# A change to a kernel

A Trainium2 kernel in raw Bass. Each change is traced through the code before it is run; then its result is given, and at the end why.

## The inputs

From the reference program:

~~~python
D_MODEL = 1024
BATCH = 1
SEQ = 512
DEPTH = 2
H_A = 8
NOPE = 64
ROPE_D = 32
V_A = 64
Q_LORA = 256
KV_LORA = 128
W_A = H_A * V_A
H_B = 8
HD_B = 64
W_B = H_B * HD_B
H_C = 8
HD_C = 64
W_C = H_C * HD_C
DECAY_LORA = 64
AAA_LORA = 64
MV_LORA = 32
SHIFT_COLS = 3 * W_C + DECAY_LORA + AAA_LORA
ROPE_THETA = 10000.0
Q_BLOCK = 128
RWKV_DECAY_SCALE = 0.606531
GN_EPS = 64e-5
EPS = 1e-6
NEG_INF = -1e30
IN_SIZES = (Q_LORA, KV_LORA, ROPE_D, W_A,
            W_B, W_B, W_B, H_B, W_B,
            SHIFT_COLS, W_C,
            3 * D_MODEL)
IN_COLS = sum(IN_SIZES)
RWKV_SIZES = (W_C, W_C, W_C, DECAY_LORA, AAA_LORA)
A_WIDTH = 512
A_CONV = 3
B_WIDTH = 512
B_CONV = 31
C_HEADS = 8
C_HEAD_DIM = 64
IDX_HEADS = 8
IDX_DIM = 32
TOPK_MAX = 256
DIFF_HEADS = 4
DIFF_HEAD_DIM = 64
NUM_BUCKETS = 32
MAX_DISTANCE = 128
N_ATTN_HEADS = C_HEADS + DIFF_HEADS
N_GROUPS = 4
EXPERTS_PER_GROUP = 8
N_EXPERTS = N_GROUPS * EXPERTS_PER_GROUP
TOP_E = 2
D_EXPERT = 512
MOE_BLOCK = 128
def setup_inputs(seed=0):
    out = dict(first_inputs(seed))
    for name, value in second_inputs(seed + 1).items():
        if name != "x":
            out[name + "_2"] = value
    return out
def setup_inputs(seed=0):
    import zlib
    import numpy as np
    out = dict(_drawn_inputs(seed))
    spreads = {}
    factors = {'mla_qa_g': 8.0,
     'mla_kva_g': 8.0,
     'mla_q_g': 8.0,
     'mla_knope_g': 8.0,
     'mla_krope_g': 8.0,
     'fox_q_g': 8.0,
     'fox_k_g': 8.0,
     'rwkv_k_k': 3.587,
     'rwkv_lnx_g': 4.075,
     'rwkv_lnx_b': 4.476,
     'ab_conv_b_bias_2': 8.0,
     'ab_ln_g_2': 14.773,
     'ab_ln_b_2': 64.0,
     'diff_lam_2': 2.983,
     'diff_norm_g_2': 15.286,
     'moe_br_g_2': 64.0,
     'moe_br_e_2': 64.0,
     'rel_bias_2': 3.773,
     'norm_g_2': 2.727,
     'ada_b_2': 3.682}
    for name, (base, spread) in spreads.items():
        noise = np.random.default_rng([zlib.crc32(name.encode()), seed]).standard_normal(out[name].shape)
        drawn = base * np.exp(spread * noise) if base else spread * noise
        out[name] = jnp.asarray(drawn.astype(out[name].dtype))
    for name, factor in factors.items():
        out[name] = (out[name] * factor).astype(out[name].dtype)
    return out
~~~

## The kernel

This version passes the check below. Parts that the changes do not touch are left out, as marked.

~~~python
from contextlib import ExitStack, nullcontext, contextmanager
import numpy as np
import concourse.bass as bass
from concourse import mybir
F32 = mybir.dt.float32
I32 = mybir.dt.int32
ALU = mybir.AluOpType
ACT = mybir.ActivationFunctionType
AX = mybir.AxisListType
P = 128
SEQ = 512
TILES = SEQ // P
D = 1024
DC = D // P
DEPTH = 2
BANK = 512
# ... lines 17 to 21 left out
WC = W // P
# ... lines 23 to 28 left out
CH = 64
NCH = SEQ // CH
SUB = 16
COL = {}
# ... lines 33 to 35 left out
    COL[_name] = _at
# ... lines 37 to 40 left out
        self.sem, self.base, self.total = sem, 0, 0
    def at(self, n):
        return self.sem, self.base + n
    def inc(self, n=1, times=1):
        self.total += n * times
        return self.sem, n
class Chip:
    def __init__(self, nc, ctx):
        self.nc, self.ctx = nc, ctx
        self.free, self.made = [], 0
        self.dirty, self.cleared = [], []
        self.bank = [ctx.enter_context(nc.psum_tensor(f"bank{i}", [P, BANK], F32)) for i in range(8)]
    def name_tables(self, t):
        self.ident, self.causal_add, self.ones, self.head_ones = t["ident"], t["causal_add"], t["ones"], t["head_ones"]
        self.chunk_masks = t["chunk_masks"].rearrange("p (n t) -> p n t", n=4)
        self.sub_lower, self.sub_upper, self.off_sub = t["sub_lower"], t["sub_upper"], t["off_sub"]
        self.before, self.block_starts, self.numbers, self.number = t["before"], t["block_starts"], t["numbers"], t["number"]
# ... lines 58 to 60 left out
    def sb(self, name, shape, dt=F32):
        return self.ctx.enter_context(self.nc.sbuf_tensor(name, shape, dt))
    def new_count(self):
        self.made += 1
        return Count(self.ctx.enter_context(self.nc.semaphore(f"count{self.made}")))
# ... lines 66 to 68 left out
            def _(sp):
                for c in self.dirty:
                    sp.sem_clear(c.sem)
        self.cleared, self.dirty = self.dirty + self.cleared, []
# ... lines 73 to 76 left out
        st = Stage(self, name)
# ... lines 78 to 85 left out
class Stage:
    serial = 0
    def __init__(self, chip, name):
        self.chip, self.name, self.counts = chip, name, []
        Stage.serial += 1
        self.id = Stage.serial
    def sb(self, name, shape, dt=F32):
        return self.ctx.enter_context(self.chip.nc.sbuf_tensor(f"{name}_{self.id}", shape, dt))
    def count(self, name, fresh=False):
# ... lines 95 to 104 left out
    def chain(self, eng, name):
        c, n = self.count(name), [0]
        def link(ins):
            n[0] += 1
            ins.then_inc(*c.inc())
            eng.wait_ge(*c.at(n[0]))
        return link
def gemm(chip, name, loads, jobs, slots=3, stage=None):
# ... lines 113 to 129 left out
        def _(sp):
            for i, load in enumerate(loads):
                if i >= n_slots:
                    sp.wait_ge(*summed.at(last_job[i - n_slots] + 1))
                for n, (dst, src) in enumerate(pieces[i]):
                    sp.dma_start(dst, src).then_inc(*loaded[i % n_slots][n].inc(16))
# ... lines 136 to 155 left out
        def _(act):
            evacuate(act, "act")
        @st.block.vector
        def _(dve):
            evacuate(dve, "dve")
# ... lines 161 to 164 left out
    def fm(self, act_fm, dram, c0, chunks, evac_of, eng="act", after=None):
# ... lines 166 to 184 left out
def over(ap, shape, axis):
    return ap.unsqueeze(axis).to_broadcast(shape)
class Roots:
# ... lines 188 to 194 left out
    def __call__(self, dve, link, ap, ins):
        self.n += 1
        ins.then_inc(*self.asked.inc())
        dve.wait_ge(*self.rooted.at(self.n))
        link(dve.reciprocal(ap, ap))
def group_rms(dve, link, root, out, x, sq, r, n, gain=None):
    shape = list(x.shape)
# ... lines 202 to 209 left out
    shape = [P, TILES, heads, h]
# ... lines 211 to 214 left out
        ins = dve.tensor_tensor(t[i], a, b, ALU.mult)
# ... lines 216 to 218 left out
def norm_to_fm(chip, x, fm, finish, rows=None, normed_tm=None):
    with chip.stage("norm") as st:
# ... lines 221 to 223 left out
        turned, moved = st.count("chunk_transposed"), st.count("chunk_moved")
        root = Roots(st)
        @st.block.scalar
        def _(act):
# ... lines 228 to 230 left out
            for c in range(DC):
                act.wait_ge(*turned.at(c + 1))
                finish(act, fm[:, c, :], chip.bank[c % 4][:, :], c).then_inc(*moved.inc())
        @st.block.vector
        def _(dve):
# ... lines 236 to 238 left out
            for t in range(TILES):
                if rows is None:
                    dve.tensor_scalar(xn[:, t, :], x[:, t, :], ss[:, t:t + 1], None, ALU.mult).then_inc(*normed.inc())
                else:
                    link(dve.scalar_tensor_tensor(xn[:, t, :], x[:, t, :], ss[:, t:t + 1], rows[0], ALU.mult, ALU.mult))
                    dve.tensor_tensor(xn[:, t, :], xn[:, t, :], rows[1], ALU.add).then_inc(*normed.inc())
        @st.block.tensor
        def _(pe):
            pe.wait_ge(*normed.at(TILES))
            for c in range(DC):
# ... lines 249 to 252 left out
                last.then_inc(*turned.inc())
def cols_of(dram, c0, n):
    kc = dram.shape[0] // P
    def load(slot):
        dst = slot[:, 0:kc * n].rearrange("p (k n) -> p k n", k=kc)
        src = dram[:, c0:c0 + n].rearrange("(k p) n -> p k n", p=P)
# ... lines 259 to 276 left out
def copy_to(dst):
    def fn(eng, psum):
        if eng.engine == mybir.EngineType.DVE:
            return eng.tensor_copy(dst, psum)
# ... lines 281 to 287 stand in the diff
        kT = [st.sb(f"kT{i}", [dk, SEQ]) for i in range(2)]
        prob = [st.sb(f"prob{i}", [P, SEQ]) for i in range(4)]
        pT = [st.sb(f"pT{i}", [P, TILES, SEQ]) for i in range(2)]
        nmax, sums = st.sb("nmax", [P, steps]), st.sb("sums", [P, steps])
        if bias is not None:
# ... lines 293 to 295 left out
        turned, qmoved, kmoved = st.count("qk_transposed"), st.count("q_moved"), st.count("k_moved")
# ... lines 297 to 306 left out
        B = chip.bank
        width = [(i + 1) * P if causal else SEQ for i in range(TILES)]
        if bias is not None:
            @st.block.sync
            def _(sp):
                for h in range(heads):
                    if h >= 2:
# ... lines 314 to 319 stand in the diff
                for n, (w, _) in enumerate(side_jobs):
                    if n >= 2:
                        sp.wait_ge(*side_summed.at(n - 1))
                    sp.dma_start(side_w[n % 2][:, :, :], w.rearrange("(k p) n -> p k n", p=P)).then_inc(*side_loaded[n % 2].inc(16))
        @st.block.tensor
        def _(pe):
# ... lines 326 to 334 left out
            def transpose_qk(h):
# ... lines 336 to 341 left out
                last.then_inc(*turned.inc())
# ... lines 343 to 381 left out
        def _(act):
            def move_q(h):
                act.wait_ge(*turned.at(h + 1))
                if h >= 2:
                    act.wait_ge(*scored.at(TILES * (h - 1)))
                act.activation(qT[h % 2][:, :], B[0][0:dk, :], ACT.Copy).then_inc(*qmoved.inc())
            move_q(0)
            for s in range(steps + 2):
# ... lines 390 to 399 left out
                if 0 < s <= steps and s % every == 0 and s // every <= n_side:
                    n = s // every - 1
                    act.wait_ge(*side_summed.at(n + 1))
                    act.activation(side_jobs[n][1], B[7][:, :], ACT.Copy).then_inc(*side_moved.inc())
                if s >= 2:
# ... lines 405 to 409 left out
                    act.activation(pT[h % 2][:, 0:n // P, i * P:(i + 1) * P],
                                   B[4 + s % 2][:, 0:n].rearrange("p (j q) -> p j q", q=P), ACT.Copy).then_inc(*pmoved.inc())
# ... lines 412 to 463 left out
def gate_jobs(fm, w_in, c0, sg):
    return [(w_in[:, c0 + c * P:c0 + (c + 1) * P], sg[:, c, :]) for c in range(DC)]
def merge(chip, sg, o_fm, w_p, merged, first, gate=None):
    work = Work()
    after = None
    if gate is not None:
        h, w_in, c0 = gate
        after = work.fm(h, w_in, c0, DC, lambda c: lambda act, ps: act.activation(sg[:, c, :], ps, ACT.Sigmoid))
    dst = merged if first else sg
# ... lines 473 to 477 left out
            def _(dve):
                dve.tensor_tensor(merged[:, :, :], merged[:, :, :], sg[:, :, :], ALU.add)
def silu_gate(work, fm, dram, c0, gate):
    work.fm(fm, dram, c0, WC, lambda c: lambda act, ps: act.activation(gate[:, c, :], ps, ACT.Silu))
def mla(chip, l, io, par, row, fm, o_fm, sg):
    with ExitStack() as ctx:
        def sb(name, shape):
            return ctx.enter_context(chip.nc.sbuf_tensor(f"mla_{name}_{l}", shape, F32))
        w_in = io["w_in"][l]
# ... lines 487 to 515 left out
                def _(pe):
                    pe.wait_ge(*normed.at(1))
                    for c in range(3):
                        for t in range(TILES):
                            last = pe.transpose(chip.bank[c][:, t * P:(t + 1) * P], low[:, t, c * P:(c + 1) * P], chip.ident)
                        last.then_inc(*turned.inc())
# ... lines 522 to 536 left out
                def pairs_of(t, c):
                    def pairs(w):
                        return [(ckvT[:, 0, t * P:(t + 1) * P], w[:, c * BANK:(c + 1) * BANK])]
                    return pairs
# ... lines 541 to 550 left out
                def _(act):
                    root.serve(act, ss[:, :], QK_A ** -0.5)
                    root.serve(act, ss[:, :])
# ... lines 554 to 564 left out
        attention(chip, "mla_attention", q, k, lambda h, j: v[:, j, h, :], QK_A, head_rows(o_fm), head_rows(gate),
                  side=(fm, gate_jobs(fm, w_in, COL["ga"], sg)))
def fox(chip, l, io, par, row, fm, o_fm, sg):
    DK = HD + 2
    with ExitStack() as ctx:
        def sb(name, shape):
            return ctx.enter_context(chip.nc.sbuf_tensor(f"fox_{name}_{l}", shape, F32))
        w_in = io["w_in"][l]
# ... lines 573 to 577 left out
        with ExitStack() as inner:
            def sbi(name, shape):
                return inner.enter_context(chip.nc.sbuf_tensor(f"fox_{name}_{l}", shape, F32))
# ... lines 581 to 592 left out
            with chip.stage("fox_heads") as st:
                absed, exped, logged = st.count("abs_ready"), st.count("exp_ready"), st.count("log_ready")
                summed, turned = st.count("cumsum_ready"), st.count("cumsum_transposed")
# ... lines 596 to 605 left out
                def _(dve):
# ... lines 607 to 618 left out
                    dve.wait_ge(*turned.at(1))
# ... lines 620 to 625 left out
                def _(pe):
                    pe.wait_ge(*summed.at(1))
                    for t in range(TILES):
                        last = pe.transpose(chip.bank[0][:, t * HEADS:(t + 1) * HEADS], ff[:, 1, t * P:(t + 1) * P],
# ... lines 630 to 636 stand in the diff
    with ExitStack() as ctx:
        def sb(name, shape):
            return ctx.enter_context(nc.sbuf_tensor(f"rwkv_{name}_{l}", shape, F32))
# ... lines 640 to 644 left out
        with ExitStack() as inner:
            def sbi(name, shape):
                return inner.enter_context(nc.sbuf_tensor(f"rwkv_{name}_{l}", shape, F32))
# ... lines 648 to 654 left out
            with chip.stage("rwkv_in") as st:
# ... lines 656 to 679 left out
                def _(act):
                    for n in range(2):
                        act.activation(lead[:, n, 0:1], chip.ident[:, 0:1], ACT.Copy, scale=0.0)
                    for c in range(n_chunks):
# ... lines 684 to 686 left out
                        act.activation(lead[:, c % 2, 1:SEQ + 1], chip.bank[c % 4][:, :], ACT.Copy).then_inc(*moved.inc())
                @st.block.vector
                def _(dve):
                    link = st.chain(dve, "shift_step")
                    diff = st.sb("diff", [P, SEQ])
                    for c in range(n_chunks):
                        dst = r[:, c, :] if c < 4 else k[:, c - 4, :] if c < 8 else vT[:, c - 8, :] if c < 12 else lora
# ... lines 694 to 696 left out
                        ins = dve.scalar_tensor_tensor(dst, diff[:, :], par("mu", c), x[:, 1:SEQ + 1], ALU.mult, ALU.add)
                        ins.then_inc(*freed.inc())
# ... lines 699 to 703 left out
                    def _(dve):
                        dve.tensor_copy(v_first[:, :, :], vT[:, :, :])
# ... lines 706 to 711 left out
                    def _(sp):
                        sp.dma_start(vdown[:, :, :], io["rwkv_v_down"][l - 1].rearrange("(k p) n -> p k n", p=P)
                                     ).then_inc(*vloaded.inc(16))
                        sp.dma_start(vup[:, :], io["rwkv_v_up"][l - 1]).then_inc(*vloaded.inc(16))
# ... lines 716 to 837 left out
            def _(pe):
                pe.wait_ge(*normed.at(1))
                for c in range(WC):
                    for t in range(TILES):
                        last = pe.transpose(chip.bank[c][:, t * P:(t + 1) * P], y[:, t, c * P:(c + 1) * P], chip.ident)
                    last.then_inc(*turned.inc())
            @st.block.scalar
            def _(act):
                root.serve(act, ms[:, 1, :])
                for c in range(WC):
                    act.wait_ge(*turned.at(c + 1))
                    act.activation(ln[:, c, :], chip.bank[c][:, :], ACT.Identity, scale=par("lnx_g", c),
                                   bias=par("lnx_b", c)).then_inc(*scaled.inc())
def rwkv_core(chip, l, left, right, vT, p_end, y):
    nc = chip.nc
    with ExitStack() as ctx:
        def sb(name, shape):
            return ctx.enter_context(nc.sbuf_tensor(f"core_{name}_{l}", shape, F32))
# ... lines 856 to 858 left out
        M, Q, E, X = ([sb(f"{n}{s}", [P, 4, P]) for s in range(2)] for n in ("M", "Q", "E", "X"))
# ... lines 860 to 1027 left out
            def _(pe):
                for n, (products, _) in enumerate(rounds):
                    if n >= 2:
                        pe.wait_ge(*moved.at(n - 1))
                    products(pe, chip.bank[4 * (n % 2):4 * (n % 2) + 4]).then_inc(*done.inc())
            @st.block.vector
            def _(dve):
                link = st.chain(dve, "chunk_step")
                for n, (_, move) in enumerate(rounds):
                    dve.wait_ge(*done.at(n + 1))
                    move(dve, link, chip.bank[4 * (n % 2):4 * (n % 2) + 4]).then_inc(*moved.inc())
# ... lines 1039 to 1045 left out
GROUPS, PER_GROUP = 4, 8
EXPERTS = GROUPS * PER_GROUP
D_EXP = 512
FC = D_EXP // P
SLOTS = 64
ITEMS = 2 * SEQ // SLOTS + EXPERTS + 4
# ... lines 1052 to 1071 left out
            def _(act):
                c = par("c")
                act.activation(cond[:, :, :], over(c, [P, DC, P], 2), ACT.Silu)
# ... lines 1075 to 1096 left out
            def _(dve):
                for n in range(2):
                    s = mod[:, 3 * n + 1, :]
                    dve.scalar_tensor_tensor(s, s, 1.0, gains[:, n, :], ALU.add, ALU.mult)
# ... lines 1101 to 1115 left out
            def _(dve):
                dve.tensor_tensor(x[:, :, :], x[:, :, :], y[:, :, :], ALU.add)
def conv_mixers(chip, io, par, fm, x, gate_row):
    w_in = io["ab_w_in"][0]
    with ExitStack() as ctx:
        def sb(name, shape):
            return ctx.enter_context(chip.nc.sbuf_tensor(f"conv_{name}", shape, F32))
# ... lines 1123 to 1197 left out
        table, before = st.sb("table", [P, 4 * BIAS_HEADS]), st.sb("before", [P, 4 * BIAS_HEADS])
# ... lines 1199 to 1201 left out
        cleared, loaded, ready = st.count("cleared"), st.count("loaded"), st.count("table_ready")
# ... lines 1203 to 1205 left out
        def _(pool):
            pool.memset(table[:, :], 0.0)
            pool.memset(before[:, :], 0.0).then_inc(*cleared.inc())
# ... lines 1209 to 1251 left out
def attn_mixers(chip, io, par, fm, x, gate_row, scratch):
    w_in = io["cd_w_in"][0]
    lambda_init = 0.8 - 0.6 * float(np.exp(-0.3))
    with ExitStack() as ctx:
        def sb(name, shape, dt=F32):
            return ctx.enter_context(chip.nc.sbuf_tensor(f"attn_{name}", shape, dt))
# ... lines 1258 to 1270 left out
        with ExitStack() as outer:
            q, k, v = (outer.enter_context(chip.nc.sbuf_tensor(f"topk_{n}", [P, TILES, HEADS, HD], F32)) for n in "qkv")
            with ExitStack() as inner:
# ... lines 1274 to 1298 left out
                    def _(pe):
                        pe.wait_ge(*loaded.at(64))
                        product(pe, chip.bank[0][:, :], [(wk[:, k, :, :].rearrange("p r n -> p (r n)"), fm[:, k, :]) for k in range(DC)]
                                ).then_inc(*summed.inc())
                    @st.block.scalar
                    def _(act):
                        act.wait_ge(*summed.at(1))
                        act.activation(kiT[:, :], chip.bank[0][:, :], ACT.Copy)
# ... lines 1307 to 1313 left out
                with chip.stage("top_keys") as st:
# ... lines 1315 to 1327 left out
                    def _(act):
                        for n in range(TILES * IDX_HEADS):
                            act.wait_ge(*summed.at(n + 1))
                            if n >= 2:
                                act.wait_ge(*added.at(n - 1))
                            act.activation(rel[n % 2][:, :], chip.bank[n % 4][:, :], ACT.Relu).then_inc(*rectified.inc())
                    @st.block.tensor
                    def _(pe):
                        pe.wait_ge(*rectified.at(TILES * IDX_HEADS))
                    heads_in(("q_c", "k_c", "v_c"), (q, k, v), eng="act", stage=st)
                    @st.block.vector
                    def _(dve):
                        link = st.chain(dve, "top_step")
                        for n in range(TILES * IDX_HEADS):
# ... lines 1342 to 1344 left out
                            dve.scalar_tensor_tensor(masks[:, t, :], rel[n % 2][:, :], wi[:, t, h:h + 1], base, ALU.mult, ALU.add
                                                     ).then_inc(*added.inc())
                            dve.wait_ge(*added.at(n + 1))
# ... lines 1348 to 1356 left out
        with ExitStack() as inner:
            def sbi(name, shape):
                return inner.enter_context(chip.nc.sbuf_tensor(f"diff_{name}", shape, F32))
# ... lines 1360 to 1365 left out
            with chip.stage("diff_out") as st:
# ... lines 1367 to 1372 left out
                def _(sp):
                    sp.dma_start(lam[:, :, :].rearrange("p a d -> p (a d)"), io["diff_lam"].to_broadcast([P, 4 * HD])
                                 ).then_inc(*loaded.inc(16))
                @st.block.scalar
                def _(act):
                    act.wait_ge(*dotted.at(1))
                    act.activation(ex[:, 0:2], ex[:, 0:2], ACT.Exp).then_inc(*exped.inc())
                    for h in range(DIFF_HEADS):
                        root.serve(act, rr[:, h, :], 1.0 - lambda_init)
                @st.block.tensor
                def _(pe):
                    pe.wait_ge(*squared.at(1))
                    for h in range(DIFF_HEADS):
                        pe.matmul(chip.bank[h][:, :], chip.ones, sq[:, h, :], start=True, stop=True).then_inc(*summed.inc())
                @st.block.vector
                def _(dve):
# ... lines 1389 to 1391 left out
                    dve.tensor_reduce(ex[:, 0:2], pr[:, :, :], AX.X, ALU.add).then_inc(*dotted.inc())
# ... lines 1393 to 1399 left out
                    for h in range(DIFF_HEADS):
                        dve.wait_ge(*summed.at(h + 1))
                        root(dve, link, rr[:, h, :], dve.tensor_scalar(rr[:, h, :], chip.bank[h][:, :], 1.0 / DIFF_V, EPS,
                                                                       ALU.mult, ALU.add))
# ... lines 1404 to 1410 stand in the diff
        gemm(chip, "router", [cols_of(io["router_w"][i], 0, n_r)],
             [j[:3] + ("dve",) + j[4:] for j in tm_jobs(0, fm, DC, n_r, 0, n_r, lambda t: copy_to(lg[:, t, :]))])
        with chip.stage("route") as st:
            rb, m = st.sb("rb", [P, n_r]), st.sb("m", [P, 8, TILES])
            a4, g4, t4 = (st.sb(n, [P, TILES, GROUPS]) for n in ("a4", "g4", "t4"))
# ... lines 1416 to 1421 stand in the diff
            @st.block.scalar
            def _(act):
                act.wait_ge(*shifted.at(1))
                act.activation(a4[:, :, :], a4[:, :, :], ACT.Exp).then_inc(*exped.inc())
                act.wait_ge(*shifted.at(2))
                act.activation(m[:, 3, :], m[:, 3, :], ACT.Exp).then_inc(*exped.inc())
            @st.block.vector
            def _(dve):
# ... lines 1430 to 1441 left out
                dve.tensor_tensor(a4[:, :, :], lgg, over(m[:, 0, :], [P, TILES, GROUPS], 2), ALU.subtract).then_inc(*shifted.inc())
# ... lines 1443 to 1446 left out
                for t in range(TILES):
                    link(dve.tensor_tensor(fine[:, t], lg[:, t, GROUPS:n_r].rearrange("p (g e) -> p g e", g=GROUPS),
                                           over(g4[:, t, :], shape[:1] + shape[2:], 2), ALU.mult))
                    link(dve.tensor_reduce(sel[:, t, :], fine[:, t].rearrange("p g e -> p e g"), AX.X, ALU.add))
                first_best(o1[:, :, :], sel[:, :, :], m[:, 2, :], t8[:, :, :], PER_GROUP)
                link(dve.scalar_tensor_tensor(sel[:, :, :], o1[:, :, :], TAKEN, sel[:, :, :], ALU.mult, ALU.add))
                first_best(o2[:, :, :], sel[:, :, :], m[:, 3, :], t8[:, :, :], PER_GROUP)
                dve.tensor_tensor(m[:, 3, :], m[:, 3, :], m[:, 2, :], ALU.subtract).then_inc(*shifted.inc())
# ... lines 1455 to 1479 stand in the diff
        ranked, placed, turned, taken = st.count("ranked"), st.count("placed"), st.count("turned"), st.count("hot_ready")
        tabled = st.count("tables_done")
        B = chip.bank
        @st.block.tensor
        def _(pe):
            for t in range(TILES):
                product(pe, B[0][:, t * E:(t + 1) * E], [(chip.before, routed[:, t, :])] +
                        [(chip.ones, routed[:, u, :]) for u in range(t)])
            product(pe, B[0][:, TILES * E:(TILES + 1) * E], [(chip.ones, routed[:, u, :]) for u in range(TILES)]
                    ).then_inc(*ranked.inc())
# ... lines 1490 to 1502 stand in the diff
            link = st.chain(dve, "plan_step")
            dve.wait_ge(*ranked.at(1))
            total = B[0][:, TILES * E:(TILES + 1) * E]
            link(dve.tensor_tensor(t3[:, :, :], over(total, [P, E, SEQ // SLOTS], 2),
                                   over(chip.block_starts, [P, E, SEQ // SLOTS], 1), ALU.is_gt))
            link(dve.tensor_reduce(blocks[:, :], t3[:, :, :], AX.X, ALU.add))
# ... lines 1509 to 1513 left out
            dve.tensor_tensor(slot[:, :, :], slot[:, :, :], over(blocks[:, :], [P, TILES, E], 1), ALU.add).then_inc(*placed.inc())
            link(dve.tensor_scalar(half[:, :], chip.numbers[0:1, 0:ITEMS], 2.0, None, ALU.mult))
            link(dve.tensor_scalar(half[:, :], half[:, :], last[0:1, E - 1:E], None, ALU.is_lt))
            link(dve.tensor_reduce(row[:, 0:1], half[:, :], AX.X, ALU.add))
            dve.wait_ge(*turned.at(1))
# ... lines 1519 to 1525 stand in the diff
            dve.wait_ge(*tabled.at(1))
# ... lines 1527 to 1543 stand in the diff
            return st.count(name, fresh=True)
        gate_loaded, up_loaded, down_loaded = one("gate_loaded"), one("up_loaded"), one("down_loaded")
# ... lines 1546 to 1566 stand in the diff
                    sp.dma_start(wg[s][:, :, :], expert_of("moe_w_gate", e[s])).then_inc(*gate_loaded.inc(16))
                sp.wait_ge(*up_done.at(p + 1))
                for s in range(2):
                    sp.dma_start(wu[s][:, :, :], expert_of("moe_w_up", e[s])).then_inc(*up_loaded.inc(16))
# ... lines 1571 to 1576 stand in the diff
                pe.sem_inc(c.sem, 1)
            def gather(q):
                pe.wait_ge(*picked.at(q + 1))
                pe.wait_ge(*filled.at(q + 1))
                for k in range(DC):
                    ins = product(pe, B[6 + k // 4][:, (k % 4) * P:(k % 4 + 1) * P],
                                  [(h[:, t, k * P:(k + 1) * P], pick[:, t, :, :].rearrange("p a s -> p (a s)")) for t in range(TILES)])
                ins.then_inc(*gathered.inc())
            def side_by_side(bank, chunks, lhs, weights, cols):
                for k in range(chunks):
                    for s in range(2):
# ... lines 1588 to 1631 stand in the diff
                for n in range(2):
                    ins = act.activation(hs[:, 4 * n:4 * n + 4, :], B[6 + n][:, :].rearrange("p (k n) -> p k n", k=4), ACT.Copy)
                ins.then_inc(*filled.inc())
            fill(0)
# ... lines 1636 to 1704 stand in the diff
        def sb(name, shape):
            return ctx.enter_context(nc.sbuf_tensor(name, shape, F32))
        mod = sb("mod", [P, 6, D])
        params = sb("params2", [P, N_P2])
        scratch = nc.dram_tensor("bias_scratch", [4 * BIAS_HEADS, TILES, P // 4, SEQ], F32, kind="Internal").ap()
# ... lines 1710 to 1715 left out
            def _(sp):
                sp.dma_start(params[:, :], io["params_2"]).then_inc(*loaded.inc(16))
                sp.wait_ge(*loaded.at(16))
        for i in range(DEPTH):
            modulation(chip, i, io, par, mod)
            with nc.sbuf_tensor(f"mixer_fm_{i}", [P, DC, SEQ], F32) as fm:
# ... lines 1722 to 1728 left out
        with chip.stage("final_norm") as st:
# ... lines 1730 to 1733 left out
            def _(sp):
                sp.dma_start(g[:, :], io["norm_rows"][2 * DEPTH:2 * DEPTH + 1, :].to_broadcast([P, D])).then_inc(*loaded.inc(16))
            @st.block.scalar
            def _(act):
                for t in range(TILES):
                    act.activation(sq[:, t, :], x[:, t, :], ACT.Square, accum_out=ss[:, t:t + 1]).then_inc(*squared.inc())
                root.serve(act, ss[:, :])
# ... lines 1741 to 1748 left out
def first_block(chip, io, x, params, rows):
    nc = chip.nc
    with ExitStack() as ctx:
        def sb(name, shape):
            return ctx.enter_context(nc.sbuf_tensor(name, shape, F32))
        fm = sb("fm", [P, DC, SEQ])
# ... lines 1755 to 1757 left out
        for l in range(DEPTH):
# ... lines 1759 to 1767 left out
            with nc.sbuf_tensor(f"merge_gate_{l}", [P, DC, SEQ], F32) as sg:
# ... lines 1769 to 1776 left out
            for c in range(2):
                loads.append(cols_of(io["w_out"][l], c * BANK, BANK))
                def add(t, c=c):
                    dst = x[:, t, c * BANK:(c + 1) * BANK]
# ... lines 1781 to 1791 left out
ROW_AT, N_ROW = {}, 0
# ... lines 1793 to 1820 left out
             ("before", row < col), ("block_starts", np.tile(SLOTS * np.arange(SEQ // SLOTS)[None, :], (P, 1))),
             ("numbers", np.tile(np.arange(max(SLOTS, ITEMS))[None, :], (P, 1))), ("number", i[:, None]),
             ("chunk_keep", keep), ("cos", tok(np.cos(ang))), ("sin", tok(np.sin(ang)))]
    at, where = 0, {}
# ... lines 1825 to 1828 left out
def program(nc, io, out):
    with ExitStack() as ctx:
        chip = Chip(nc, ctx)
# ... lines 1832 to 1835 left out
        rows = chip.sb("rows", [P, N_ROW])
        chip.name_tables({name: consts[:, at:at + n] for name, (at, n) in where.items()})
        with chip.stage("start") as st:
            loaded = st.count("inputs_loaded")
            @st.block.sync
            def _(sp):
                sp.dma_start(x[:, :, :], io["x"].rearrange("o (t p) d -> p (o t) d", p=P)).then_inc(*loaded.inc(16))
                sp.dma_start(consts[:, :], io["shape_consts"]).then_inc(*loaded.inc(16))
# ... lines 1844 to 1849 stand in the diff
            stored = st.count("output_stored")
            @st.block.sync
            def _(sp):
                sp.dma_start(out.rearrange("o (t p) d -> p (o t) d", p=P), x[:, :, :]).then_inc(*stored.inc(16))
                sp.wait_ge(*stored.at(16))
# ... lines 1855 to 1857 left out
def laid_out(inputs):
# ... lines 1859 to 1863 left out
    cols, rows = [], []
# ... lines 1865 to 1898 left out
    io = {k[3:]: nc.dram_tensor(k, v.shape, mybir.dt.from_np(v.dtype), kind="ExternalInput").ap() for k, v in arrays.items()}
# ... lines 1900 to 1903 left out
~~~

## The check

Each version is built for the chip and then run in the instruction-level simulator with its race detector on. The run must end, and the outputs must be finite and agree with the reference within bounds. A version can fail by a data race, a semaphore race, a deadlock, NaN or inf, wrong values, a read of memory that it has not written, or a refusal by the build. The simulator fills memory that was never written with NaN and refuses most reads of bytes that still belong to an earlier tile.

## Change 1, to the kernel above

~~~diff
--- before.py
+++ after.py
@@ -281,7 +281,7 @@
         return eng.activation(dst, psum, ACT.Copy)
     return fn
 def attention(chip, name, q, k, v, dk, out_fm, gate, dv=HD, heads=HEADS, causal=True, scale=1.0, bias=None, masks=None,
-              side=None):
+              side=None, cleared_rows=None):
     steps = heads * TILES
     with chip.stage(name) as st:
         qT = [st.sb(f"qT{i}", [dk, SEQ]) for i in range(2)]
@@ -314,6 +314,15 @@
                         sp.wait_ge(*maxed.at(TILES * (h - 1)))
                     for dst, src in bias(h):
                         sp.dma_start(dst(bias_sb[h % 2]), src).then_inc(*loaded[h % 2].inc(16))
+        if cleared_rows is not None:
+            zero, zeroed, wiped = st.sb("zero", [P, D]), st.count("zero_ready"), chip.new_count()
+            @st.block.gpsimd
+            def _(pool):
+                pool.memset(zero[:, :], 0.0).then_inc(*zeroed.inc())
+                pool.wait_ge(*zeroed.at(1))
+                for n in range(cleared_rows.shape[0] // P):
+                    pool.dma_start(cleared_rows[n * P:(n + 1) * P, :], zero[:, :]).then_inc(*wiped.inc(16))
+                pool.wait_ge(*wiped.at(wiped.total))
         if side:
             @st.block.sync
             def _(sp):
@@ -630,7 +639,7 @@
                                             chip.ident[0:HEADS, 0:HEADS])
                     last.then_inc(*turned.inc())
         attention(chip, "fox_attention", q, k, lambda h, j: v[:, j, h, :], DK, head_rows(o_fm), head_rows(gate),
-                  side=(fm, gate_jobs(fm, w_in, COL["gb"], sg)))
+                  side=(fm, gate_jobs(fm, w_in, COL["gb"], sg)), cleared_rows=chip.expert_rows if l == 0 else None)
 def rwkv(chip, l, io, par, fm, o_fm, v_first):
     nc = chip.nc
     w_in = io["w_in"][l]
@@ -1404,7 +1413,7 @@
                         link(dve.scalar_tensor_tensor(y_fm[:, WC + h, :], maps[:, 2 * h, :], par("diff_norm_g"), rr[:, h, :],
                                                       ALU.mult, ALU.mult))
         add_gated(chip, "attn_out", x, y_fm, io["cd_w_out"][0], gate_row)
-def route(chip, i, io, fm, gates, routed):
+def route(chip, i, io, fm, choice, weight, routed):
     n_r = GROUPS + EXPERTS
     with ExitStack() as ctx:
         lg = ctx.enter_context(chip.nc.sbuf_tensor(f"logits_{i}", [P, TILES, n_r], F32))
@@ -1416,6 +1425,7 @@
             fine, sel = st.sb("fine", [P, TILES, GROUPS, PER_GROUP]), st.sb("sel", [P, TILES, PER_GROUP])
             o1, o2, t8 = (st.sb(n, [P, TILES, PER_GROUP]) for n in ("o1", "o2", "t8"))
             loaded, shifted, exped = st.count("loaded"), st.count("shifted"), st.count("exped")
+            chosen = st.count("choice_placed")
             @st.block.sync
             def _(sp):
                 sp.dma_start(rb[:, :], io["router_b"][i:i + 1, :].to_broadcast([P, n_r])).then_inc(*loaded.inc(16))
@@ -1455,25 +1465,23 @@
                 dve.wait_ge(*exped.at(2))
                 link(dve.tensor_scalar(m[:, 4, :], m[:, 3, :], 1.0, None, ALU.add))
                 link(dve.reciprocal(m[:, 4, :], m[:, 4, :]))
-                link(dve.tensor_tensor(m[:, 4, :], m[:, 4, :], m[:, 1, :], ALU.mult))
-                link(dve.tensor_tensor(m[:, 5, :], m[:, 4, :], m[:, 3, :], ALU.mult))
-                e8 = [P, TILES, PER_GROUP]
-                link(dve.tensor_tensor(t8[:, :, :], o1[:, :, :], o2[:, :, :], ALU.add))
-                link(dve.tensor_tensor(o1[:, :, :], o1[:, :, :], over(m[:, 4, :], e8, 2), ALU.mult))
-                link(dve.tensor_tensor(o2[:, :, :], o2[:, :, :], over(m[:, 5, :], e8, 2), ALU.mult))
-                link(dve.tensor_tensor(o1[:, :, :], o1[:, :, :], o2[:, :, :], ALU.add))
-                for dst, src in ((gates, o1), (routed, t8)):
-                    dv = dst[:, :, :].rearrange("p t (g e) -> p t g e", g=GROUPS)
+                link(dve.tensor_tensor(weight[:, 0, :], m[:, 4, :], m[:, 1, :], ALU.mult))
+                link(dve.tensor_tensor(weight[:, 1, :], weight[:, 0, :], m[:, 3, :], ALU.mult))
+                for n, src in enumerate((o1, o2)):
+                    dv = choice[:, n].rearrange("p t (g e) -> p t g e", g=GROUPS)
                     for t in range(TILES):
-                        link(dve.tensor_tensor(dv[:, t], over(g4[:, t, :], shape[:1] + shape[2:], 2),
-                                               over(src[:, t, :], shape[:1] + shape[2:], 1), ALU.mult))
-def plan(chip, i, gates, routed, slot_of, gate_of, counts):
+                        dve.tensor_tensor(dv[:, t], over(g4[:, t, :], shape[:1] + shape[2:], 2),
+                                          over(src[:, t, :], shape[:1] + shape[2:], 1), ALU.mult).then_inc(*chosen.inc())
+                dve.wait_ge(*chosen.at(2 * TILES))
+                dve.tensor_tensor(routed[:, :, :], choice[:, 0], choice[:, 1], ALU.add)
+def plan(chip, i, choice, routed, slot_of, row_of, counts):
     E = EXPERTS
     with chip.stage("plan") as st:
         slot, t3 = st.sb("slot", [P, TILES, E]), st.sb("t3", [P, E, TILES * 2])
         blocks, first = st.sb("blocks", [P, E]), st.sb("first", [P, E])
         last = st.sb("last", [P, E])
-        slotT, gateT = st.sb("slotT", [E, SEQ]), st.sb("gateT", [E, SEQ])
+        slotT = st.sb("slotT", [E, SEQ])
+        mine, rowf = st.sb("mine", [P, 2 * TILES, E]), st.sb("rowf", [P, 2 * TILES])
         rangeT, hot = st.sb("rangeT", [E, 2]), st.sb("hot", [E, ITEMS])
         row = st.sb("row", [1, 1 + ITEMS])
         half = st.sb("half", [1, ITEMS])
@@ -1490,13 +1498,11 @@
             pe.wait_ge(*placed.at(1))
             for t in range(TILES):
                 pe.transpose(B[1][0:E, t * P:(t + 1) * P], slot[:, t, :], chip.ident)
-                pe.transpose(B[2][0:E, t * P:(t + 1) * P], gates[:, t, :], chip.ident)
             pe.transpose(B[3][0:E, 0:P], first[:, :], chip.ident)
             pe.transpose(B[3][0:E, P:2 * P], last[:, :], chip.ident).then_inc(*turned.inc())
             pe.wait_ge(*taken.at(1))
             for t in range(TILES):
                 pe.matmul(B[4][:, t * ITEMS:(t + 1) * ITEMS], slotT[:, t * P:(t + 1) * P], hot[:, :], start=True, stop=True)
-                pe.matmul(B[5][:, t * ITEMS:(t + 1) * ITEMS], gateT[:, t * P:(t + 1) * P], hot[:, :], start=True, stop=True)
             pe.matmul(B[6][0:1, 0:ITEMS], chip.number[0:E, :], hot[:, :], start=True, stop=True).then_inc(*tabled.inc())
         @st.block.vector
         def _(dve):
@@ -1519,7 +1525,6 @@
             link(dve.tensor_copy(rangeT[:, 0:1], B[3][0:E, 0:1]))
             link(dve.tensor_copy(rangeT[:, 1:2], B[3][0:E, P:P + 1]))
             link(dve.tensor_copy(slotT[:, :], B[1][0:E, :]))
-            link(dve.tensor_copy(gateT[:, :], B[2][0:E, :]))
             link(dve.tensor_scalar(hot[:, :], chip.numbers[0:E, 0:ITEMS], rangeT[:, 0:1], None, ALU.is_ge))
             dve.scalar_tensor_tensor(hot[:, :], chip.numbers[0:E, 0:ITEMS], rangeT[:, 1:2], hot[:, :], ALU.is_lt, ALU.mult
                                      ).then_inc(*taken.inc())
@@ -1527,17 +1532,19 @@
             shape = [P, TILES, ITEMS]
             link(dve.scalar_tensor_tensor(slot_of[:, :, :], over(chip.numbers[:, 0:ITEMS], shape, 1), -float(SLOTS),
                                           B[4][:, 0:TILES * ITEMS].rearrange("p (t j) -> p t j", t=TILES), ALU.mult, ALU.add))
-            link(dve.tensor_copy(gate_of[:, :, :], B[5][:, 0:TILES * ITEMS].rearrange("p (t j) -> p t j", t=TILES)))
+            for n in range(2):
+                link(dve.tensor_tensor(mine[:, n * TILES:(n + 1) * TILES, :], choice[:, n], slot[:, :, :], ALU.mult))
+            link(dve.tensor_reduce(rowf[:, :], mine[:, :, :], AX.X, ALU.add))
+            link(dve.tensor_copy(row_of[:, :], rowf[:, :]))
             link(dve.tensor_copy(row[:, 1:1 + ITEMS], B[6][0:1, 0:ITEMS]))
             link(dve.tensor_copy(counts[:, :], row[:, :]))
-def item_experts(chip, i, io, h, slot_of, gate_of, counts, acc):
+def item_experts(chip, i, io, h, slot_of, counts, gate_row, made):
     B = chip.bank
-    n_spread = TILES * 2
     with chip.stage("items") as st:
         wg, wu = ([st.sb(f"{n}{s}", [P, DC, D_EXP]) for s in range(2)] for n in ("wg", "wu"))
         wd = [st.sb(f"wd{s}", [P, FC, D]) for s in range(2)]
-        pick, spread = st.sb("pick", [P, TILES, 2, SLOTS]), st.sb("spread", [P, TILES, 2, SLOTS])
-        spreadT, y = st.sb("spreadT", [P, SEQ]), st.sb("y", [P, D])
+        pick = st.sb("pick", [P, TILES, 2, SLOTS])
+        y = st.sb("y", [P, D])
         hs = st.sb("hs", [P, DC, P])
         hid, hidT = st.sb("hid", [P, D_EXP]), st.sb("hidT", [P, FC, P])
         def one(name):
@@ -1546,21 +1553,16 @@
         gate_done, up_done, down_done = one("gate_done"), one("up_done"), one("down_done")
         silued, hidden, hturned, hmoved = one("silu"), one("hidden"), one("hidden_turned"), one("hidden_moved")
         picked, gathered, filled = one("picked"), one("gathered"), one("slots_filled")
-        weighed, turned, tmoved = one("spread_ready"), one("spread_turned"), one("spread_moved")
-        yready, spreaded, added, cleared = one("y_ready"), one("spread_product"), one("added"), one("cleared")
+        yready, ystored, yfree, yread = one("y_ready"), one("y_stored"), one("y_free"), one("y_read")
         def pairs_of(eng):
             return eng.value_load(counts[0:1, 0:1], min_val=1, max_val=ITEMS // 2 - 1)
-        @st.block.gpsimd
-        def _(pool):
-            pool.memset(spreadT[:, :], 0.0)
-            pool.memset(y[:, :], 0.0)
-            pool.memset(acc[:, :, :], 0.0).then_inc(*cleared.inc())
         @st.block.sync
         def _(sp):
             def expert_of(name, e):
                 w = io[name].rearrange("l e a n -> (l e) a n")
                 return w[bass.ds(e + i * EXPERTS, 1), :, :].rearrange("o (k p) n -> p (o k) n", p=P)
-            with sp.Fori(0, pairs_of(sp)) as p:
+            n = pairs_of(sp)
+            with sp.Fori(0, n) as p:
                 e = [sp.value_load(counts[0:1, bass.ds(p * 2 + s + 1, 1)], min_val=0, max_val=EXPERTS - 1) for s in range(2)]
                 sp.wait_ge(*gate_done.at(p + 1))
                 for s in range(2):
@@ -1571,6 +1573,14 @@
                 sp.wait_ge(*down_done.at(p + 1))
                 for s in range(2):
                     sp.dma_start(wd[s][:, :, :], expert_of("moe_w_down", e[s])).then_inc(*down_loaded.inc(16))
+        @st.block.gpsimd
+        def _(pool):
+            pool.sem_inc(yfree.sem, 1)
+            with pool.Fori(0, pairs_of(pool)) as p:
+                pool.wait_ge(*yready.at(p + 1))
+                pool.dma_start(made[bass.ds(p * P, P), :], y[:, :]).then_inc(*ystored.inc(16))
+                pool.wait_ge(*ystored.at(16 * p + 16))
+                pool.sem_inc(yfree.sem, 1)
         @st.block.tensor
         def _(pe):
             for c in (gate_done, up_done, down_done):
@@ -1588,44 +1598,27 @@
                         rows = slice(s * SLOTS, (s + 1) * SLOTS)
                         ins = pe.matmul(bank[rows, :], lhs[:, k, rows], weights[s][:, k, cols], start=(k == 0), stop=(k == chunks - 1))
                 return ins
-            def spread_back(p):
-                pe.wait_ge(*tmoved.at(p + 1))
-                pe.wait_ge(*yready.at(p + 1))
-                for n in range(n_spread):
-                    t, d = divmod(n, 2)
-                    pe.wait_ge(*added.at(n_spread * p + n + 1))
-                    pe.matmul(B[4 + n % 2][:, :], spreadT[:, t * P:(t + 1) * P], y[:, d * BANK:(d + 1) * BANK],
-                              start=True, stop=True).then_inc(*spreaded.inc())
-            pe.wait_ge(*cleared.at(1))
             gather(0)
             n = pairs_of(pe)
             with pe.Fori(0, n) as p:
                 pe.wait_ge(*filled.at(p + 2))
-                pe.wait_ge(*yready.at(p + 1))
                 pe.wait_ge(*gate_loaded.at(32 * p + 32))
                 side_by_side(B[0], DC, hs, wg, slice(0, D_EXP)).then_inc(*gate_done.inc())
                 pe.wait_ge(*up_loaded.at(32 * p + 32))
                 side_by_side(B[1], DC, hs, wu, slice(0, D_EXP)).then_inc(*up_done.inc())
-                spread_back(p)
+                gather(p + 1)
                 pe.wait_ge(*hidden.at(p + 1))
                 for f in range(FC):
                     ins = pe.transpose(B[2][:, f * P:(f + 1) * P], hid[:, f * P:(f + 1) * P], chip.ident)
                 ins.then_inc(*hturned.inc())
-                pe.wait_ge(*weighed.at(p + 1))
-                for t in range(TILES):
-                    ins = pe.transpose(B[3][:, t * P:(t + 1) * P], spread[:, t, :, :].rearrange("p a s -> p (a s)"), chip.ident)
-                ins.then_inc(*turned.inc())
                 pe.wait_ge(*hmoved.at(p + 1))
                 pe.wait_ge(*down_loaded.at(32 * p + 32))
+                pe.wait_ge(*yread.at(p + 1))
                 for d in range(2):
-                    ins = side_by_side(B[d], FC, hidT, wd, slice(d * BANK, (d + 1) * BANK))
+                    ins = side_by_side(B[4 + d], FC, hidT, wd, slice(d * BANK, (d + 1) * BANK))
                 ins.then_inc(*down_done.inc())
-                gather(p + 1)
-            spread_back(n)
         @st.block.scalar
         def _(act):
-            act.wait_ge(*cleared.at(1))
-            act.sem_inc(yready.sem, 1)
             act.sem_inc(filled.sem, 1)
             def fill(q):
                 act.wait_ge(*gathered.at(q + 1))
@@ -1636,69 +1629,75 @@
             with act.Fori(0, pairs_of(act)) as p:
                 act.wait_ge(*gate_done.at(p + 2))
                 act.activation(hid[:, :], B[0][:, :], ACT.Silu).then_inc(*silued.inc())
+                act.wait_ge(*up_done.at(p + 2))
+                fill(p + 1)
                 act.wait_ge(*hturned.at(p + 1))
                 act.activation(hidT[:, :, :], B[2][:, :].rearrange("p (f n) -> p f n", f=FC), ACT.Copy).then_inc(*hmoved.inc())
-                act.wait_ge(*down_done.at(p + 2))
-                for n in range(2):
-                    ins = act.activation(y[:, n * BANK:(n + 1) * BANK], B[n][:, :], ACT.Copy)
-                ins.then_inc(*yready.inc())
-                fill(p + 1)
         @st.block.vector
         def _(dve):
-            dve.sem_inc(added.sem, 2)
-            dve.wait_ge(*cleared.at(1))
-            dve.sem_inc(tmoved.sem, 1)
+            dve.sem_inc(yread.sem, 1)
             slots = over(chip.numbers[:, 0:SLOTS], [P, TILES, SLOTS], 1)
             def make_pick(q):
                 for a in range(2):
                     ins = dve.tensor_tensor(pick[:, :, a, :], slots,
                                             slot_of[:, :, bass.ds(q * 2 + a, 1)].to_broadcast([P, TILES, SLOTS]), ALU.is_equal)
                 ins.then_inc(*picked.inc())
-            def add_spread(p):
-                for n in range(n_spread):
-                    t, d = divmod(n, 2)
-                    dve.wait_ge(*spreaded.at(n_spread * p + n + 1))
-                    dst = acc[:, t, d * BANK:(d + 1) * BANK]
-                    dve.tensor_tensor(dst, dst, B[4 + n % 2][:, :], ALU.add).then_inc(*added.inc())
             make_pick(0)
             n = pairs_of(dve)
             with dve.Fori(0, n) as p:
-                dve.wait_ge(*picked.at(p + 1))
-                for a in range(2):
-                    ins = dve.tensor_tensor(spread[:, :, a, :], pick[:, :, a, :],
-                                            gate_of[:, :, bass.ds(p * 2 + a, 1)].to_broadcast([P, TILES, SLOTS]), ALU.mult)
-                ins.then_inc(*weighed.inc())
                 dve.wait_ge(*gathered.at(p + 1))
-                dve.wait_ge(*weighed.at(p + 1))
                 make_pick(p + 1)
                 dve.wait_ge(*silued.at(p + 1))
                 dve.wait_ge(*up_done.at(p + 2))
                 dve.tensor_tensor(hid[:, :], B[1][:, :], hid[:, :], ALU.mult).then_inc(*hidden.inc())
-                add_spread(p)
-                dve.wait_ge(*turned.at(p + 1))
-                dve.tensor_copy(spreadT[:, :], B[3][:, :]).then_inc(*tmoved.inc())
-            add_spread(n)
+                dve.wait_ge(*down_done.at(p + 2))
+                dve.wait_ge(*yfree.at(p + 1))
+                for d in range(2):
+                    cols = slice(d * BANK, (d + 1) * BANK)
+                    ins = dve.tensor_tensor(y[:, cols], B[4 + d][:, :], gate_row[:, cols], ALU.mult)
+                ins.then_inc(*yready.inc())
+                dve.wait_ge(*yready.at(p + 1))
+                dve.sem_inc(yread.sem, 1)
 def experts(chip, i, io, x, norm_rows, gate_row):
     with ExitStack() as ctx:
         def sb(name, shape, dt=F32):
             return ctx.enter_context(chip.nc.sbuf_tensor(f"experts_{name}_{i}", shape, dt))
-        acc, h = sb("acc", [P, TILES, D]), sb("h", [P, TILES, D])
-        slot_of, gate_of = sb("slot_of", [P, TILES, ITEMS]), sb("gate_of", [P, TILES, ITEMS])
-        counts = sb("counts", [1, 1 + ITEMS], I32)
-        with ExitStack() as inner:
-            gates, routed = (inner.enter_context(chip.nc.sbuf_tensor(f"{n}_{i}", [P, TILES, EXPERTS], F32)) for n in ("gates", "routed"))
-            fm = inner.enter_context(chip.nc.sbuf_tensor(f"experts_fm_{i}", [P, DC, SEQ], F32))
-            norm_to_fm(chip, x, fm, plain, norm_rows, h)
-            route(chip, i, io, fm, gates, routed)
-            plan(chip, i, gates, routed, slot_of, gate_of, counts)
-        item_experts(chip, i, io, h, slot_of, gate_of, counts, acc)
+        made = chip.expert_rows
+        weight, row_of = sb("weight", [P, 2, TILES]), sb("row_of", [P, 2 * TILES], I32)
+        with ExitStack() as items:
+            h = items.enter_context(chip.nc.sbuf_tensor(f"experts_h_{i}", [P, TILES, D], F32))
+            slot_of = items.enter_context(chip.nc.sbuf_tensor(f"experts_slot_of_{i}", [P, TILES, ITEMS], F32))
+            counts = items.enter_context(chip.nc.sbuf_tensor(f"experts_counts_{i}", [1, 1 + ITEMS], I32))
+            with ExitStack() as inner:
+                choice = inner.enter_context(chip.nc.sbuf_tensor(f"choice_{i}", [P, 2, TILES, EXPERTS], F32))
+                routed = inner.enter_context(chip.nc.sbuf_tensor(f"routed_{i}", [P, TILES, EXPERTS], F32))
+                fm = inner.enter_context(chip.nc.sbuf_tensor(f"experts_fm_{i}", [P, DC, SEQ], F32))
+                norm_to_fm(chip, x, fm, plain, norm_rows, h)
+                route(chip, i, io, fm, choice, weight, routed)
+                plan(chip, i, choice, routed, slot_of, row_of, counts)
+            item_experts(chip, i, io, h, slot_of, counts, gate_row, made)
         chip.clear_fresh()
         with chip.stage("moe_residual") as st:
+            rows = st.sb("rows", [P, 2 * TILES, D])
+            fetched = chip.rows_fetched
+            once = [st.count(f"tile{t}_once") for t in range(TILES)]
+            order = [(t, n) for t in range(TILES) for n in range(2)]
+            @st.block.gpsimd
+            def _(pool):
+                for t, n in order:
+                    at = n * TILES + t
+                    pool.indirect_dma_start(out=rows[:, at, :], out_offset=None, in_=made,
+                                            in_offset=bass.IndirectOffsetOnAxis(ap=row_of[:, at:at + 1], axis=0)
+                                            ).then_inc(*fetched[at].inc(16))
             @st.block.vector
             def _(dve):
-                link = st.chain(dve, "residual_step")
-                link(dve.tensor_tensor(acc[:, :, :], acc[:, :, :], over(gate_row, [P, TILES, D], 1), ALU.mult))
-                dve.tensor_tensor(x[:, :, :], x[:, :, :], acc[:, :, :], ALU.add)
+                for t, n in order:
+                    at = n * TILES + t
+                    dve.wait_ge(*fetched[at].at(16 * (i + 1)))
+                    if n:
+                        dve.wait_ge(*once[t].at(1))
+                    dve.scalar_tensor_tensor(x[:, t, :], rows[:, at, :], weight[:, n, t:t + 1], x[:, t, :], ALU.mult, ALU.add
+                                             ).then_inc(*once[t].inc())
 def second_block(chip, io, x):
     nc = chip.nc
     with ExitStack() as ctx:
@@ -1844,6 +1843,8 @@
                 sp.dma_start(params[:, :], io["params"]).then_inc(*loaded.inc(16))
                 sp.dma_start(rows[:, :], io["rows"].to_broadcast([P, N_ROW])).then_inc(*loaded.inc(16))
                 sp.wait_ge(*loaded.at(64))
+        chip.rows_fetched = [chip.new_count() for _ in range(2 * TILES)]
+        chip.expert_rows = nc.dram_tensor("expert_rows", [ITEMS * SLOTS, D], F32, kind="Internal").ap()
         first_block(chip, io, x, params, rows)
         second_block(chip, io, x)
         with chip.stage("end") as st:
~~~

### Trace

**Step 1. Inventory, in diff order.**
- `attention` gains `cleared_rows`: a Pool block with `zero` [128,1024], `zeroed`, `wiped`. It memsets, then DMAs into DRAM.
- `fox` passes `chip.expert_rows` at l == 0.
- - `route` writes `choice` [P,2,TILES,32] under `chosen`, and `weight` [P,2,TILES]; `gates` is gone.
- `plan` drops `gateT` and the uses of B[2] and B[5]; it adds `mine`, `rowf` and the I32 `row_of`.
- `item_experts` drops `acc`, `spread`, `spreadT` and six counts. It adds `ystored`, `yfree`, `yread` and a Pool loop storing `y`. Down products move to B[4], B[5]; `gather(p+1)` and `fill(p+1)` move earlier.
- `experts` rescopes its tensors. The residual stage gathers rows by indirect DMA under `rows_fetched`.
- `program` makes 8 counts and DRAM `expert_rows`.

**Step 2. The wipe.** ITEMS = 1024/64 + 32 + 4 = 52, so the tensor has 3328 rows and the loop makes 26 DMAs of 128 rows. The memset increments `zeroed` and Pool waits for 1 before any DMA reads `zero`. All 26 share `wiped`; does a shared count hide an unfinished one? The only wait is for the total, 26·16 = 416, which needs every increment. All 3328 rows are written, by an engine that holds the block open until they land. `expert_rows` is assigned before `first_block`. The cost is 4 KiB per partition in that stage; the full total cannot be formed from the printed lines.

**Step 3. `route`.** `o1` stays one-hot: the `TAKEN` instruction writes `sel`. `weight[:, 0]` = m4·m1 and `weight[:, 1]` = weight0·m3, both linked; these equal the old m4 and m5. The eight `choice` products read linked values and write separate slices. `dve.wait_ge(*chosen.at(2 * TILES))` waits for 8 before `routed` reads them. The Trainium skill's Vector page says the DRAIN does not protect a same-engine read after write, so this wait is needed, and it is present. The `routed` sum has no count; its reader is in `plan`, a later stage. The old residual also ended in an uncounted write to `x`, but that alone proves nothing. The stage ending lies in left-out lines, and stage separation is taken as its evident purpose.

**Step 4. `plan` row numbers.** Is `slot` an absolute row? `slot_of` = `slot` − 64·j must fall in 0..63 for a picked token, so `slot` = 64·j + s. Pair p, half a, lane s lands in DRAM row 128p + 64a + s, which for j = 2p + a is the same number. Unrouted entries of `slot` are multiplied by 0; their exact marker is in left-out lines. `mine` index n·TILES + t matches `at` in the residual. Both multiplies, the reduce and the conversion are linked. `slot` itself was completed before PE passed `placed`, and DVE has waited `turned`. Values stay below 3328, exact in fp32. Blocks number at most 16 + 32 = 48, giving 24 pairs, top row 3071; even the declared bound 25 gives 25·128 = 3200 rows.

**Step 5. Loop, first trip (p = 0).** Initial values: gate_done, up_done, down_done, filled, yfree, yread = 1.
- `gather(0)`: picked 1, filled 1; gathered becomes 1. `fill(0)` makes filled 2.
- PE waits filled 2, issues gate and up (both done counts 2), then `gather(1)`: picked 2 comes from `make_pick(1)`, which waits only gathered 1; filled 2 is met. gathered becomes 2.
- Act: gate_done 2, silu, up_done 2, `fill(1)` with gathered 2.
- DVE: silued 1, up_done 2, `hidden` 1. PE transposes, Act moves `hidT`, PE waits hmoved 1, weights 32, yread 1, then down; down_done 2.
- DVE: down_done 2, yfree 1, writes `y`, yready 1, yread 2.
- Pool: yready 1, store, ystored 16, yfree 2.

No cycle: PE's early gather needs nothing later than `fill(0)`.

**Step 6. Reuse hazards, a middle trip (p = 5).**
- `hs`: `fill(6)` waits up_done 7, the last up matmul of trip 5. The PSUM page says MATMULs complete in program order, so the gate reads are finished too.
- B[6], B[7]: `gather(6)` needs filled 7, reached when `fill(5)` has read both.
- `pick`: `make_pick(6)` needs gathered 6, set by `gather(5)`.
- B[0], B[1]: trip 6's gate follows `hidden` 6, hence both the silu and the product.
- `hid`: trip 6's silu follows Act's own wait on hturned 6.
- `hidT`: Act has lost its down_done wait. Does something replace it? Its trip 6 write waits hturned 7, from transposes issued after trip 5's down matmuls; completion order closes it.
- B[2]: trip 6's transposes follow hmoved 6.
- B[4], B[5]: trip 6's down waits yread 7, raised after yready 6.
- `y`: DVE at trip 6 waits yfree 7, raised after ystored 96, the full count of six stores with one in flight at a time.

**Step 7. Removed clears and last trip.** The `cleared` waits guarded `spreadT`, `y` and `acc`. Two are gone, and every column of `y` is written before its store. After the last pair n−1, `gather(n)` and `fill(n)` have matching producers; their result is unused, and `slot_of` columns 2n and 2n+1 stay under 52. Pool, DVE, PE, Act and SP all load the same count. DVE's `y` instruction has one PSUM input, one SBUF input and an SBUF output, which is legal. Pool touches only SBUF and DRAM.

**Step 8. Semaphores.** `yfree` is raised only by Pool's sequencer and `yread` only by DVE's, each after a completion wait. `ystored` is fresh; layer 1 needs it zero, and `chip.clear_fresh()` stands between. How a cleared count is handed out again is in lines 95 to 104, left out; whether it could move between Pool and SP DMAs is not visible.

**Step 9. Residual.** `rows` takes 32 KiB, but `h` (16 KiB) and the item stage's weights (96 KiB) have been released. Each gather has its own count, waited at 16·(i+1): 16 then 32, base 0, eight counts. For a tile's second addition, `once[t].at(1)` orders the read of `x`. DRAM rows were landed by Pool's waits; row numbers lie in written rows. Layer 1's stores to `made` follow layer 0's gathers, since DVE waited on all eight. `weight` and `row_of` live in the outer scope. Factoring the gate into `y` changes rounding only.

**Step 10. Weighing.** No fault was found. The riskiest access is the indirect read of `made`; `pool.wait_ge(*ystored.at(16 * p + 16))` and the full wipe close it. What remains is space in the fox stage, the semaphore supply and the reuse of fresh counts, all in unseen lines. The forecast is that the version should pass.

Verdict before the run: it passes the check (chance of passing: 80 in 100).

### Result

The version failed with a semaphore race.

~~~text
SemaphoreRace: Pool (I-18536) drains, which waits for semaphore $140 count41 to reach 560, the software DGE's count for the DMAs it queued on it, but the semaphore is at 272 after being decremented or cleared without a dma_reset: on hardware Pool is still waiting (dma_reset the semaphore before clearing it).
~~~

## Trying a fix

The message concerns Pool's stores: the software DGE expects 560 on `count41`, which stands at 272. 560 is 35 DMAs of 16 and 272 is 17. One item loop has at most 24 pairs, so 35 stores span both layers: most likely 18 in layer 0 (288) and 17 in layer 1. `one("y_stored")` makes `ystored` a fresh count; between the layers `chip.clear_fresh()` clears it with `sp.sem_clear(c.sem)`, which leaves the software DGE's running count at 288. The change set this off by incrementing a cleared count from `pool.dma_start(made[...])`. The repair needs a semaphore that starts at zero and is never cleared. A new count per layer supplies that; a kept one would need a runtime base. `wiped` and `rows_fetched` are already made so.

~~~diff
--- before.py
+++ after.py
@@ -1554,5 +1554,5 @@
         silued, hidden, hturned, hmoved = one("silu"), one("hidden"), one("hidden_turned"), one("hidden_moved")
         picked, gathered, filled = one("picked"), one("gathered"), one("slots_filled")
-        yready, ystored, yfree, yread = one("y_ready"), one("y_stored"), one("y_free"), one("y_read")
+        yready, ystored, yfree, yread = one("y_ready"), chip.new_count(), one("y_free"), one("y_read")
         def pairs_of(eng):
             return eng.value_load(counts[0:1, 0:1], min_val=1, max_val=ITEMS // 2 - 1)
~~~

Each layer's stores now increment their own semaphore, whose base is 0 and which `clear_fresh` never sees, so the software DGE's count and the semaphore agree, and `ystored.at(16 * p + 16)` keeps its meaning. The cost is two semaphores for the two layers, set against one fresh count fewer. The remaining risk is a fault in layer 1's residual stage or in the values, which the stop may have hidden; layer 0's residual stage likely ran already. Chance of passing: 88 in 100.

The patched version passed the check.

The pass confirms that a never-cleared `ystored` removes the fault; the patched version was not run on a chip. The fix is a cure: the stores and their waits keep their order, and no overlap is given up, at a cost of one lasting semaphore per layer. The split into 18 and 17 stores stays an inference. That `clear_fresh` runs the printed `sp.sem_clear(c.sem)` loop, and that a fresh count enters `dirty`, rests on left-out lines; the message and the pass agree with it. The try's claim that the repair needs a semaphore that is never cleared is too strict: by the message, a dma_reset before `sp.sem_clear(c.sem)` is another place to mend, and it was not tried.

## Why change 1 failed

The rule comes from the message: a semaphore that the software DGE has used, and that Pool's DMAs use again after a clear, needs the software DGE's count for it reset too; the message's way is a dma_reset before it is cleared. Before the change the printed fresh DMA counts were incremented by DMAs that SP issued, and Pool issued none in that stage. By the message, hardware Pool would still be waiting, a hang; this was not run on a chip.

The trace in hindsight. Step 8 is where it went wrong. It said "`ystored` is fresh; layer 1 needs it zero, and `chip.clear_fresh()` stands between", treating a zeroed semaphore value as a full reset. It then asked whether a count might move between Pool and SP DMAs and left that to unseen lines, although the same count on Pool in both layers was enough. Its "each after a completion wait" also passes over the first raise of `yfree` and of `yread`, which follows no wait and does no harm.

The printed code already showed what to test: `sp.sem_clear(c.sem)` stands alone, with a Pool-issued DMA on a count that it clears. Step 9 recorded the rising 16 then 32 of `rows_fetched` without asking why `ystored` differed.

Step 10's "No fault was found" falls with it. The orderings that steps 5 and 6 derive for the loop hold; the fault lay in the clear between the layers.

To carry over. When a change puts a DMA on Pool's queue, check that its completion semaphore either is never cleared or decremented or has the software DGE's count reset too, as by a dma_reset first. A zero value and satisfied loop waits do not show that the software DGE's own count agrees.
